# A change to a kernel

A Trainium2 kernel in raw Bass. Each change is traced through the code before it is run; then its result is given, and at the end why.

## The inputs

From the reference program:

~~~python
D_MODEL = 1024
BATCH = 1
SEQ = 512
DEPTH = 2
N_EVEN = (DEPTH + 1) // 2
N_ODD = DEPTH // 2
EPS = 1e-6
S5_WIDTH = D_MODEL // 2
S5_GROUP = 16
S5_GROUPS = S5_WIDTH // S5_GROUP
S5_STATE = 64
HG_WIDTH = D_MODEL - S5_WIDTH
HG_HEAD_DIM = 128
HG_HEADS = HG_WIDTH // HG_HEAD_DIM
HG_CHUNK = 32
EVEN_IN = S5_WIDTH + 4 * HG_WIDTH
HEAD_DIM = 64
N_Q_HEADS = D_MODEL // HEAD_DIM
N_KV_HEADS = max(1, N_Q_HEADS // 8)
GQA_GROUP = N_Q_HEADS // N_KV_HEADS
Q_WIDTH = N_Q_HEADS * HEAD_DIM
KV_WIDTH = N_KV_HEADS * HEAD_DIM
WINDOW = 128
ATT_BLOCK = 128
N_GROUPS = 4
EXPERTS_PER_GROUP = 4
N_EXPERTS = N_GROUPS * EXPERTS_PER_GROUP
TOP_K = 2
D_EXPERT = D_MODEL // 4
kernel_name = "hybrid_s5_hgrn2_swa_hmoe"
~~~

The reference program's inputs, by name, type and shape:

~~~text
x: float32 [1, 512, 1024]
even_mix_norm: float32 [1, 1024]
even_in_proj: float32 [1, 1024, 2560]
s5_lambda_re: float32 [1, 32, 64]
s5_lambda_im: float32 [1, 32, 64]
s5_log_step: float32 [1, 32]
s5_b_re: float32 [1, 32, 64, 16]
s5_b_im: float32 [1, 32, 64, 16]
s5_c_re: float32 [1, 32, 16, 64]
s5_c_im: float32 [1, 32, 16, 64]
s5_d: float32 [1, 512]
s5_glu_w: float32 [1, 512, 512]
hgrn_lower_bounds: float32 [3, 512]
hgrn_o_norm: float32 [1, 128]
even_out_proj: float32 [1, 1024, 1024]
odd_mix_norm: float32 [1, 1024]
odd_wqkv: float32 [1, 1024, 1280]
odd_q_norm: float32 [1, 64]
odd_k_norm: float32 [1, 64]
odd_sinks: float32 [1, 16]
odd_out_proj: float32 [1, 1024, 1024]
moe_norm: float32 [2, 1024]
moe_router_group: float32 [2, 1024, 4]
moe_router_group_bias: float32 [2, 4]
moe_router_expert: float32 [2, 1024, 16]
moe_router_expert_bias: float32 [2, 16]
moe_w_gate: float32 [2, 16, 1024, 256]
moe_w_up: float32 [2, 16, 1024, 256]
moe_w_down: float32 [2, 16, 256, 1024]
~~~

## The kernel

This version passes the check below. Parts that the changes do not touch are left out, as marked.

~~~python
import math
import concourse.bass as bass
from concourse import mybir
from contextlib import ExitStack
P = 128
SEQ, D = 512, 1024
TT, KD = SEQ // P, D // P
PAIRS = 16
STEP = 4
NSTEP = SEQ // STEP
HEADS, CH = 4, 32
NCHUNK = SEQ // CH
NQ, HD, WIN = 16, 64, 128
QW = NQ * HD
NG, EPG = 4, 4
NE = NG * EPG
FE = D // 4
SLOT = 2048
RING = 6
IN_SLOTS, GLU_SLOTS, OUT_SLOTS, EXP_SLOTS, QKV_SLOTS = 10, 1, 4, 3, 5
GLU0 = IN_SLOTS
OUT0 = GLU0 + GLU_SLOTS
EXP0 = [OUT0 + OUT_SLOTS]
QKV0 = EXP0[0] + NE * EXP_SLOTS
OUT1 = QKV0 + QKV_SLOTS
# ... lines 26 to 37 left out
CONST, N_CONST = columns([("ident", 128), ("time", 512), ("dist_first", 256), ("dist", 256), ("chunk_causal", 128),
                          ("chunk_reset", 512), ("before", 128), ("ones", 128), ("iota4", 4), ("row_of", 4 * TT),
                          ("slope", NQ), ("pair_diag", 4)])
# ... lines 41 to 48 stand in the diff
TWO_PI = 6.283185
HELD = OUT_SLOTS + NE * EXP_SLOTS
# ... lines 51 to 58 left out
def trunk(nc, x_d, stream_d, cread_d, const_d, param_d, gains_d, out_d):
    f32, i32 = mybir.dt.float32, mybir.dt.int32
    ALU, ACT, AX = mybir.AluOpType, mybir.ActivationFunctionType, mybir.AxisListType
    ctx = ExitStack()
    with ctx:
        def sb(name, n, dt=f32):
            return ctx.enter_context(nc.sbuf_tensor(name, [P, n], dt))
        def sem(name):
            return ctx.enter_context(nc.semaphore(name))
# ... lines 68 to 82 left out
        row_now, flag32 = sb("row_now", 1, i32), sb("flag32", 2, i32)
        with ExitStack() as plain:
# ... lines 85 to 90 stand in the diff
        sb("kept1", 13312 - 2048 - 2 * SLOT)
        w_hi2, w_lo2 = sb("w_hi2", SLOT, f32r), sb("w_lo2", SLOT, f32r)
        w_hi0, w_lo0 = sb("w_hi0", SLOT, f32r), sb("w_lo0", SLOT, f32r)
        sb("kept2", 22528 - 21504)
        bf16 = mybir.dt.bfloat16
        rank_hot = cut(sb("rank_hot", 2 * TT * P, bf16), 0, 2 * TT, P)
        row_values, weight_values = [sb(name, n * 2 * TT * NE, bf16)[:, :].rearrange("p (k n e) -> p k n e", n=2 * TT, e=NE)
# ... lines 98 to 108 stand in the diff
            return param[:, PARAM[name][0]:PARAM[name][1]]
        x, xs, hT = cut(x_t, 0, TT, D), cut(xs_t, 0, TT, D), cut(hT_t, 0, KD, SEQ)
# ... lines 111 to 113 left out
        uT = cut(arena, 0, 4, 512)
# ... lines 115 to 127 left out
        keep_k = cut(arena, 4608, HEADS, 512)
        qe1, ke2, ke3 = cut(hT_t, 0, HEADS, 512), cut(hT_t, 2048, HEADS, 512), cut(xs_t, 0, HEADS, 512)
        q_masked = [arena[:, 2048:4608], arena[:, 17408:19968]]
        scores = [cut(arena, 19968 + 512 * i, 4, 128) for i in range(2)]
        ke3_tm = [cut(arena, 20992 + 512 * i, 4, 128) for i in range(2)]
        sq0 = arena[:, 21504:21504 + 2048]
# ... lines 134 to 140 stand in the diff
        probsT = [cut(arena, 11904 + 2048 * i, 4, 512) for i in range(2)]
        qn = [arena[:, 21504 + QW * i:21504 + QW * (i + 1)] for i in range(2)]
        xrow = [arena[:, 1024 * i:1024 * (i + 1)] for i in range(2)]
        xT, hidT = cut(arena, 2048, KD, 128), cut(arena, 4608, 2, 128)
# ... lines 145 to 162 left out
        def sm(*dims):
            v = cut(small, at[0], *dims)
            at[0] += math.prod(dims)
            return v
# ... lines 167 to 173 left out
        ossq, ostd = sm(16), sm(16)
        S5_END = at[0]
        w_pair, w_rows, over_weights = sm(2, TT), sm(NE), sm(OVER_TILES)
        ranks, beyond, flag_f = sm(2 * TT), sm(2 * TT), sm(1)
        group_exp, gap4, gap, gate_sum, pair_sum = sm(TT, 4), sm(TT, 4), sm(TT), sm(TT), sm(TT)
        picked_rank, absent = sm(2 * TT, 16), sm(NE)
# ... lines 180 to 186 stand in the diff
        const_rest, param_rest = sem("const_rest"), sem("param_rest")
        x_in = [sem(f"x_in{i}") for i in range(TT)]
        slot_full = [sem(f"slot_full{i}") for i in range(RING)]
        slot_free = sem("slot_free")
        consts_set = sem("consts_set")
        std_done, rstd_done, xs_done = sem("std_done"), sem("rstd_done"), sem("xs_done")
        turned_psum, hT_done = sem("turned_psum"), sem("hT_done")
        turns_done, trig_done, coefs_done, bT_psum, bT_done = (sem("turns_done"), sem("trig_done"), sem("coefs_done"),
                                                               sem("bT_psum"), sem("bT_done"))
        lbsub = sem("lbsub")
# ... lines 197 to 199 left out
        u_psum, u_done, proj_psum, proj_done = sem("u_psum"), sem("u_done"), sem("proj_psum"), sem("proj_done")
        taps_psum, taps_done = sem("taps_psum"), sem("taps_done")
        bu_done, prod_done, state_done = sem("bu_done"), sem("prod_done"), sem("state_done")
        y_used, y_sum, gelu_done, glu_psum, glu_sig, a_done = (sem("y_used"), sem("y_sum"), sem("gelu_done"),
                                                               sem("glu_psum"), sem("glu_sig"), sem("a_done"))
        hg_act, hg_dve, hg_sub, hg_zero = sem("hg_act"), sem("hg_dve"), sem("hg_sub"), sem("hg_zero")
        keep_done, sum_done = sem("keep_done"), sem("sum_done")
        sc_psum, sc_done, ktr_psum, ktm_done, inc_psum, st_done, qm_done, o_psum, o_out = [
            sem(n) for n in ("sc_psum", "sc_done", "ktr_psum", "ktm_done", "inc_psum", "st_done", "qm_done", "o_psum", "o_out")]
        osq_done, ostd_done, on_done, otr_psum = [
            sem(n) for n in ("osq_done", "ostd_done", "on_done", "otr_psum")]
        mix_psum, mix_done = sem("mix_psum"), sem("mix_done")
        left_hi_done, left_lo_done = sem("left_hi_done"), sem("left_lo_done")
# ... lines 213 to 218 stand in the diff
        tok_psum, tok_even, tok_odd = sem("tok_psum"), sem("tok_even"), sem("tok_odd")
        logit_psum, logit_read, gaps_done, exps_done, mask_done, rank_psum, hot_done, list_psum, route_done = [
            sem(n) for n in ("logit_psum", "logit_read", "gaps_done", "exps_done", "mask_done", "rank_psum", "hot_done", "list_psum",
                             "route_done")]
        flags_done, flag_psum, flag_set = sem("flags_done"), sem("flag_psum"), sem("flag_set")
        rows_in, got_row = sem("rows_in"), [sem(f"got_row{i}") for i in range(2)]
        xT_psum, xT_hi_done, xT_done, silu_done, hid_done, hidT_psum, hidT_hi_done, hidT_done, yrow_done = [
            sem(n) for n in ("xT_psum", "xT_hi_done", "xT_done", "silu_done", "hid_done", "hidT_psum", "hidT_hi_done",
                             "hidT_done", "yrow_done")]
        sums_in, weighed, weights_psum = sem("sums_in"), sem("weighed"), sem("weights_psum")
        rows_made, late_in, first_row_in = sem("rows_made"), sem("late_in"), sem("first_row_in")
        stored = [sem(f"stored{i}") for i in range(2)]
        over = [{n: sem(f"over_{n}{layer}") for n in ("hot", "list_psum", "listed", "weights", "row", "xT_psum", "xT", "gate_up",
# ... lines 232 to 234 left out
        def slot(i):
            at = ring_at(i) % RING * SLOT
            return ring[:, at:at + SLOT]
# ... lines 238 to 253 left out
        def _(sp):
            for tt in range(TT):
                sp.dma_start(x[:, tt, :], x_d[tt * P:(tt + 1) * P, :]).then_inc(x_in[tt], 16)
            for j in range(RING):
                sp.dma_start(slot(j), stream_d[j, :, :]).then_inc(slot_full[j], 16)
# ... lines 259 to 261 left out
            for r in range(RING, len(RING_STREAM)):
                i, old = RING_STREAM[r], RING_STREAM[r - RING]
                for layer in range(2):
                    if i == EXP0[layer] + (1, 3)[layer]:
                        sp.wait_ge((qm_done, att_psum)[layer], (HEADS, 8)[layer])
# ... lines 267 to 284 left out
        def _(pool):
            nc.gpsimd.memset(eps_t, EPS).then_inc(consts_set, 1)
            nc.gpsimd.memset(half_pi, math.pi / 2).then_inc(consts_set, 1)
            def exact_exp(out, z, k, r, t):
                ts, tt_ = nc.gpsimd.tensor_scalar, nc.gpsimd.tensor_tensor
# ... lines 290 to 432 left out
            experts(0)
            experts_over(0)
# ... lines 435 to 443 stand in the diff
                nc.gpsimd.tensor_tensor(pr, pr, inverse, ALU.mult).then_inc(p_norm, 1)
            experts(1)
# ... lines 446 to 449 left out
        def _(act):
            act.dma_start(param[:, 0:FIRST_PARAM], param_d[:, 0:FIRST_PARAM]).then_inc(param_in, 16)
            act.dma_start(ident, const_d[:, 0:P]).then_inc(const_in, 16)
            def weights_hi(layer, s):
                i = (OUT0, OUT1)[layer] + s
                full, turn = filled(i)
# ... lines 456 to 464 stand in the diff
                act.activation(std[:, tt:tt + 1], ssq[:, tt:tt + 1], ACT.Sqrt, bias=eps_t, scale=1.0 / D).then_inc(std_done, 1)
            def norm(occ):
                for tt in range(TT + 1):
# ... lines 468 to 470 left out
                    if tt >= 1:
                        act.wait_ge(rstd_done, TT * occ + tt)
                        act.activation(xs[:, tt - 1, :], x[:, tt - 1, :], ACT.Copy, scale=rstd[:, tt - 1:tt]).then_inc(xs_done, 1)
            def expert_hi(layer, m):
# ... lines 475 to 480 left out
                if m == 1:
                    act.wait_ge(mix_psum, 8 * layer + TT + 1)
                if m == 2:
                    act.wait_ge(mix_psum, 8 * layer + 2 * TT)
                if m >= 3:
                    act.wait_ge(w_used, used(layer, m - 3))
                act.activation(w_hi[pair], held_slot(layer, m), ACT.Copy).then_inc(w_hi_done, 1)
            def token_turns(layer):
# ... lines 489 to 492 left out
                for tt in range(TT + 1):
                    if tt >= 1:
# ... lines 495 to 498 left out
                        act.activation(tokT[(tt - 1) % 2][:, 0:4, :], PS[:, 0, :].rearrange("p (a b) -> p a b", b=128),
                                       ACT.Copy).then_inc(tok_even, 1)
                    if tt < TT:
                        act.wait_ge(mix_done, 8 * layer + TT + tt + 1)
# ... lines 503 to 518 left out
            for cb in range(4):
                act.wait_ge(u_psum, cb + 1)
                act.activation(uT[:, cb, :].rearrange("p (s c) -> p s c", c=NSTEP),
                               PS[:, 2 + cb % 2, :].rearrange("p (c s) -> p s c", s=STEP), ACT.Copy).then_inc(u_done, 1)
# ... lines 523 to 587 left out
            def experts(layer):
# ... lines 589 to 597 left out
                def silu(e):
                    act.wait_ge(w_used, used(layer, gate_slot(e) + 1))
                    act.activation(gate_s, PS[:, 2, 0:FE], ACT.Silu).then_inc(silu_done, 1)
                def hidden_his(n):
                    act.wait_ge(hidT_psum, n + 1)
                    act.activation(hid_hi, PS[:, 3, 0:256].rearrange("p (a b) -> p a b", b=128), ACT.Copy).then_inc(hidT_hi_done, 1)
                def result_rows(e):
                    act.wait_ge(w_used, used(layer, down_slot(e)))
                    if layer or e >= 2:
                        act.wait_ge(stored[e % 2], (base // 2 + e // 2) * 16)
                    act.activation(yrow[e % 2], PS[:, 4:6, :].rearrange("p a b -> p (a b)"), ACT.Copy).then_inc(yrow_done, 1)
# ... lines 609 to 629 left out
            def experts_over(layer):
                def body(s):
                    with act.Fori(0, OVER_TILES) as q:
# ... lines 633 to 635 left out
                        act.activation(yrow[0], PS[:, 4:6, :].rearrange("p a b -> p (a b)"), ACT.Copy).then_inc(s["yrow"], 1)
# ... lines 637 to 643 left out
            token_turns(0)
            experts(0)
# ... lines 646 to 659 stand in the diff
            def exps(u):
                pr = probs[u % 2]
                act.wait_ge(m_done, 2 * u + 1)
                for h in range(8):
                    act.activation(pr[:, h, :], pr[:, h, :], ACT.Exp, bias=am[u % 2][:, h:h + 1],
                                   accum_out=aes[u % 2][:, h:h + 1])
                act.activation(ane[u % 2], ane[u % 2], ACT.Exp).then_inc(p_exp, 1)
            def normed_odd(u):
                pr = probs[u % 2]
                act.wait_ge(m_done, 2 * (u + 1))
                for h in range(1, 8, 2):
                    ins = act.activation(pr[:, h, :], pr[:, h, :], ACT.Copy, scale=asum[u % 2][:, h:h + 1])
                ins.then_inc(p_norm_odd, 1)
            def turned_probs(u):
                for b in range(4):
                    act.wait_ge(pt_psum, 4 * u + b + 1)
                    act.activation(probsT[u % 2][:, b, :], PS[:, 5 + b % 2, :], ACT.Copy).then_inc(pt_done, 1)
            def attended_hi(u):
                act.wait_ge(att_psum, u + 1)
                n, jq = u // 2, u % 2
# ... lines 680 to 703 stand in the diff
        @block.vector
        def _(dve):
            V = nc.vector
            def tt_(out, a, b, op):
                return V.tensor_tensor(out, a, b, op)
            def ts(out, a, s1, op0, s2=None, op1=None):
                return V.tensor_scalar(out, a, s1, s2, op0, op1) if op1 is not None else V.tensor_scalar(out, a, s1, None, op0)
            def stt(out, a, s, b, op0, op1):
                return V.scalar_tensor_tensor(out, a, s, b, op0, op1)
            def inverse(occ, tt):
                dve.wait_ge(std_done, TT * occ + tt + 1)
                V.reciprocal(rstd[:, tt:tt + 1], std[:, tt:tt + 1]).then_inc(rstd_done, 1)
# ... lines 716 to 722 left out
            for tt in range(TT + 1):
                if tt < TT:
                    inverse(0, tt)
                if tt >= 1:
# ... lines 727 to 733 stand in the diff
            tt_(t5, li, li, ALU.mult)
            dve.drain()
            tt_(t4, t4, t5, ALU.add)
            dve.drain()
            V.reciprocal(inv_den, t4)
            def expert_lo(layer, m):
                pair = (m + 2) % 3
                dve.wait_ge(w_hi_done, held(layer, m))
                tt_(w_lo[pair], held_slot(layer, m), w_hi[pair], ALU.subtract).then_inc(w_lo_done, 1)
            raw = par("bounds").rearrange("p (a b) -> p a b", b=HEADS)
# ... lines 744 to 747 left out
            tt_(lbexp, raw, lbmax.unsqueeze(1).to_broadcast([P, 3, HEADS]), ALU.subtract).then_inc(lbsub, 1)
# ... lines 749 to 773 left out
            b_re, b_im = (v.rearrange("p (a b) -> p a b", b=32) for v in in_b)
# ... lines 775 to 963 left out
            V.reduce_sum(ossq, sq0.rearrange("p (a b) -> p a b", b=128), AX.X).then_inc(osq_done, 1)
# ... lines 965 to 980 left out
            for b in range(4):
                dve.wait_ge(left_hi_done, b + 1)
                tt_(left_lo[:, 4 + b, :], catT[:, b, :], left_hi[:, b, :], ALU.subtract).then_inc(left_lo_done, 1)
            for h in range(HEADS):
                dve.wait_ge(left_hi_done, 4 + h + 1)
                tt_(left_lo[:, h, :], PS[:, 2 + h % 2, :], left_hi[:, 4 + h, :], ALU.subtract).then_inc(left_lo_done, 1)
            weights_lo(0, 1)
            def residual(layer):
                def second_half(tt):
# ... lines 990 to 993 left out
                    V.tensor_copy(tokT[tt % 2][:, 4:8, :], PS[:, 1, :].rearrange("p (a b) -> p a b", b=128)).then_inc(tok_odd, 1)
                def logits(tt):
                    dve.wait_ge(logit_psum, TT * layer + tt + 1)
                    stt(logit[:, 5 * tt:5 * tt + 5, :], PS[:, 2 + tt % 2, 0:20].rearrange("p (a b) -> p a b", b=4),
                        rstd[:, tt:tt + 1], par(f"bias{layer}").rearrange("p (a b) -> p a b", b=4), ALU.mult, ALU.add)\
# ... lines 999 to 1001 left out
                        dve.wait_ge(param_rest, 16 * (layer + 2))
                    stt(row_tile[tt], x[:, tt, :], rstd[:, tt:tt + 1], gain_row, ALU.mult, ALU.mult).then_inc(rows_made, 1)
# ... lines 1004 to 1010 stand in the diff
                weights_lo(layer, 3)
                expert_lo(layer, 0)
                for tt in range(TT + 2):
                    if tt < TT:
                        add(1, tt)
# ... lines 1016 to 1033 left out
            def route(layer):
# ... lines 1035 to 1060 left out
                tt_(taken, picks[:, 0, :, :], picks[:, 1, :, :], ALU.add).then_inc(mask_done, 1)
# ... lines 1062 to 1106 left out
                V.tensor_copy(flag32[:, 0:1], PS[:, 2, 0:1]).then_inc(flag_set, 1)
            def experts(layer):
# ... lines 1109 to 1116 left out
                def hidden_los(n):
                    dve.wait_ge(hidT_hi_done, n + 1)
                    tt_(hid_lo, PS[:, 3, 0:256].rearrange("p (a b) -> p a b", b=128), hid_hi, ALU.subtract).then_inc(hidT_done, 1)
# ... lines 1120 to 1137 left out
            def experts_over(layer):
                def body(s):
# ... lines 1140 to 1150 left out
                    with dve.Fori(0, OVER_TILES) as q:
                        dve.wait_ge(s["xT_psum"], q + 1)
                        V.tensor_copy(xT, PS[:, 0:2, :].rearrange("p a (b c) -> p (a b) c", c=128)).then_inc(s["xT"], 1)
# ... lines 1154 to 1156 left out
                        V.tensor_copy(hidT, PS[:, 3, 0:256].rearrange("p (a b) -> p a b", b=128)).then_inc(s["hidT"], 1)
# ... lines 1158 to 1162 left out
            for tt in range(TT + 1):
                if tt < TT:
                    inverse(2, tt)
# ... lines 1166 to 1193 stand in the diff
                pr = probs[u % 2]
                if u >= 2 and t == 0:
                    dve.wait_ge(pt_psum, 4 * (u - 1))
                table = con("dist_first") if u < 2 else con("dist")
                dve.wait_ge(s_psum, 2 * u + t + 1)
                for j in (2 * t, 2 * t + 1):
                    for kv in range(2):
                        head = 8 * kv + 4 * (u % 2) + j
                        ins = stt(pr[:, 2 * j + kv, :], table, con("slope")[:, head:head + 1],
                                  PS[:, kv, (j % 2) * 256:(j % 2) * 256 + 256], ALU.mult, ALU.add)
                ins.then_inc(s_biased, 1)
            def most(u):
                dve.drain()
                sink = par("sinks").rearrange("p (v q j) -> p q j v", v=2, q=2)[:, u % 2, :, :]
                m = am[u % 2]
                V.reduce_max(m, probs[u % 2], AX.X)
                dve.drain()
                m2 = m.rearrange("p (j v) -> p j v", v=2)
                tt_(m2, m2, sink, ALU.max)
                dve.drain()
                tt_(ane[u % 2].rearrange("p (j v) -> p j v", v=2), sink, m2, ALU.subtract)
                dve.drain()
                ts(m, m, -1.0, ALU.mult).then_inc(m_done, 1)
            def summed(u):
                dve.wait_ge(p_exp, u + 1)
                tt_(asum[u % 2], aes[u % 2], ane[u % 2], ALU.add)
                dve.drain()
                V.reciprocal(asum[u % 2], asum[u % 2]).then_inc(m_done, 1)
            def attended(u):
                n, jq = u // 2, u % 2
# ... lines 1224 to 1252 stand in the diff
            experts_over(1)
        @block.tensor
        def _(pe):
            mm = nc.tensor.matmul
# ... lines 1257 to 1260 left out
            pending = [0]
            def give(ins):
                if pending[0]:
                    ins.then_inc(slot_free, pending[0])
                    pending[0] = 0
# ... lines 1266 to 1401 left out
            def head_increments(h):
                pe.wait_ge(ktm_done, h + 1)
                if h == 0:
                    pe.wait_ge(y_sum, 4)
                    pe.wait_ge(proj_done, PAIRS)
# ... lines 1407 to 1446 left out
            for h in range(HEADS):
                pe.wait_ge(on_done, h + 1)
                if h >= 2:
                    pe.wait_ge(left_lo_done, 4 + h - 1)
                for blk in range(4):
                    m = slice(blk * 128, blk * 128 + 128)
                    ins = T(PS[:, 2 + h % 2, m], o_all[:, h, m], ident)
# ... lines 1454 to 1460 stand in the diff
                    for b in range(2):
                        if c >= 1:
# ... lines 1463 to 1469 left out
                def logits(tt):
                    w = par(f"router{layer}").rearrange("p (k n) -> p k n", n=20)
                    pe.wait_ge(tok_even, TT * layer + tt + 1)
                    pe.wait_ge(tok_odd, TT * layer + tt + 1)
                    if TT * layer + tt >= 2:
                        pe.wait_ge(logit_read, TT * layer + tt - 1)
# ... lines 1476 to 1505 stand in the diff
                            logits(tt - 2)
            def route(layer):
                pe.wait_ge(mask_done, layer + 1)
                mm(PS[:, 3, 0:64], con("before"), taken.rearrange("p t e -> p (t e)"), start=True, stop=False)
# ... lines 1510 to 1516 left out
                mm(PS[:, 2, 0:1], con("ones"), flag_f, start=True, stop=True).then_inc(flag_psum, 1)
# ... lines 1518 to 1527 left out
            def experts(layer):
# ... lines 1529 to 1536 left out
                def gate_up(half, e):
# ... lines 1538 to 1543 left out
                    pe.wait_ge(w_lo_done, held(layer, m))
                    pair = (m + 2) % 3
                    for q in range(4):
                        k = 4 * half + q
                        hi, lo = row_hi[e % 2][:, k, :], row_lo[e % 2][:, k, :]
# ... lines 1549 to 1551 left out
                    ins.then_inc(w_used, 1)
# ... lines 1553 to 1559 left out
                def down(e):
# ... lines 1561 to 1565 left out
                    pe.wait_ge(w_lo_done, held(layer, m))
# ... lines 1567 to 1573 left out
                    ins.then_inc(w_used, 1)
# ... lines 1575 to 1586 left out
            def experts_over(layer):
                def body(s):
# ... lines 1589 to 1592 left out
                    with pe.Fori(0, NE) as e:
                        for r in range(OVER // P):
# ... lines 1595 to 1610 left out
                            for half in range(2):
                                for k in range(2):
                                    at = 2 * SLOT + k * D + half * 512
# ... lines 1614 to 1620 stand in the diff
            turn_tile(1, 0)
# ... lines 1622 to 1629 stand in the diff
                        full(QKV0 + 2 * part + k // 4)
# ... lines 1631 to 1641 stand in the diff
                    pe.wait_ge(pt_done, 4 * (2 * tt - 1))
                for g in range(3):
                    if g == 2:
                        pe.wait_ge(qT_done, 3 * tt + 1)
                    for j in range(4 if g < 2 else 1):
                        src = qn[tt % 2][:, (4 * g + j) * 128:(4 * g + j) * 128 + 128] if g < 2 else kn[:, tt, :]
                        ins = T(PS[:, 5 + g % 2, j * 128:j * 128 + 128], src, ident)
                        if g == 0 and j == 0:
                            give(ins)
                    ins.then_inc(qtr_psum, 1)
            def att_scores(u, t):
                n, jq = u // 2, u % 2
                if t == 0 and jq == 0:
                    pe.wait_ge(qT_done, 3 * n + 3)
                if u + t:
                    pe.wait_ge(s_biased, 2 * u + t)
                for j in (2 * t, 2 * t + 1):
                    for kv in range(2):
                        d = slice(64 * kv, 64 * kv + 64)
                        ins = mm(PS[:, kv, (j % 2) * 256:(j % 2) * 256 + 256],
                                 qT1[d, 4 * jq + j, n * 128:n * 128 + 128], kT1[d, n * 128:n * 128 + 256],
                                 start=True, stop=True, tile_position=(64 * kv, 0))
                ins.then_inc(s_psum, 1)
            def attend(u):
                n = u // 2
                if u % 2 and n + 1 < TT:
                    pe.wait_ge(qT_done, 3 * n + 6)
                for b in range(4):
                    pe.wait_ge((p_norm, p_norm_odd)[b // 2], u + 1)
                    if 4 * u + b >= 2:
                        pe.wait_ge(pt_done, 4 * u + b - 1)
                    kv, kb = b // 2, b % 2
                    for j in range(4):
                        ins = T(PS[:, 5 + b % 2, j * 128:j * 128 + 128], probs[u % 2][:, 2 * j + kv, kb * 128:kb * 128 + 128], ident)
                    ins.then_inc(pt_psum, 1)
                if u >= 1:
                    pe.wait_ge(left_lo_done, 8 + u)
                for b in range(4):
                    pe.wait_ge(pt_done, 4 * u + b + 1)
                    ins = mm(PS[:, 7, :], vpad[:, n + b % 2, b // 2, :], probsT[u % 2][:, b, :], start=b == 0, stop=b == 3)
                ins.then_inc(att_psum, 1)
            whole, low, high = range(KD), range(4), range(4, KD)
            for part in range(3):
                project(0, part, whole)
# ... lines 1686 to 1710 stand in the diff
def laid_out(i):
    import numpy as np
    f = {k: np.asarray(v) for k, v in i.items()}
    def rows(w, k):
        return w.reshape(k, P, -1).transpose(1, 0, 2)
# ... lines 1716 to 1733 left out
    for layer in range(2):
# ... lines 1735 to 1740 left out
    def setp(name, v):
        a, b = PARAM[name]
        param[:, a:b] = v.reshape(P, -1) if v.ndim > 1 else v[None, :]
    for n, g in enumerate((f["even_mix_norm"][0], f["moe_norm"][0], f["odd_mix_norm"][0], f["moe_norm"][1])):
        setp(f"gain{n}", g.reshape(KD, P).T)
    for layer in range(2):
# ... lines 1747 to 1752 left out
    for name in ("b_re", "b_im"):
        b = f["s5_" + name][0].reshape(PAIRS, 2, 64, 16)
        v = np.zeros((2, 64, PAIRS, 2, 16), np.float32)
        for g in range(2):
            v[g, :, :, g, :] = b[:, g].transpose(1, 0, 2)
        setp(name, v.reshape(P, -1))
# ... lines 1759 to 1766 stand in the diff
        c = f[name][0].reshape(PAIRS, 2, 16, 64)
        for pair in range(PAIRS):
            for g in range(2):
                cread[g, :, ri, pair, g, :] = c[pair, g].T
    cread = cread.reshape(P, -1)
# ... lines 1772 to 1807 left out
~~~

## The check

Each version is built for the chip and then run in the instruction-level simulator with its race detector on. The run must end, and the outputs must be finite and agree with the reference within bounds. A version can fail by a data race, a semaphore race, a deadlock, NaN or inf, wrong values, a read of memory that it has not written, or a refusal by the build. The simulator fills memory that was never written with NaN and refuses most reads of bytes that still belong to an earlier tile. The race detector takes semaphore waits and drains, with what follows from them, as order. Queue order serves between TensorE's matmuls and transposes, except in the row-tile case below; on another engine it does not order a compute instruction's write after an earlier compute instruction's read, whatever the distance. It also counts as data races, when nothing orders them, two engines on one PSUM bank and 32-partition quadrant, reads included; two matmuls from different row tiles of one tiling mode into one bank and quadrant; and two Pool instructions in which different Q7 cores both read or both write the same 16 partitions, the cores being counted from each operand's start partition. A wait on an engine's compute instruction covers its earlier compute instructions. Most reads of SBUF or PSUM bytes last written under another tensor's name are refused, padding included.

## Change 1, to the kernel above

~~~diff
--- before.py
+++ after.py
@@ -41,8 +41,8 @@
 PARAM, N_PARAM = columns([("gain0", KD), ("gain1", KD), ("gain2", KD), ("gain3", KD), ("lam_re", PAIRS),
                           ("lam_im", PAIRS), ("log_step", PAIRS), ("d_skip", 4), ("bounds", 3 * HEADS),
                           ("router0", KD * 20), ("router1", KD * 20), ("bias0", 20), ("bias1", 20),
-                          ("b_re", PAIRS * 32), ("b_im", PAIRS * 32), ("o_gain", 128), ("q_gain", HD),
-                          ("k_gain", HD), ("sinks", NQ)])
+                          ("b_re", PAIRS * 32), ("b_im", PAIRS * 32), ("o_gain", 128), ("q_gain", 1),
+                          ("k_gain", 1), ("sinks", NQ)])
 FIRST_PARAM = PARAM["router0"][0]
 MAGIC = 1.5 * 2.0 ** 23
 MAGIC12 = 1.5 * 2.0 ** 11
@@ -85,6 +85,12 @@
             xs_t, hT_t, arena = [plain.enter_context(nc.sbuf_tensor(name, [P, n], f32))
                                  for name, n in (("xs", TT * D), ("hT", KD * SEQ), ("arena", 23552))]
         f32r = mybir.dt.float32r
+        with ExitStack() as odd:
+            for name, n in (("odd0", 2 * 4096 + 11904),):
+                odd.enter_context(nc.sbuf_tensor(name, [P, n], f32))
+            odd_lo = odd.enter_context(nc.sbuf_tensor("odd_lo", [P, SLOT], f32r))[:, :]
+            odd.enter_context(nc.sbuf_tensor("odd1", [P, 21504 - 11904 - SLOT], f32))
+            odd_hi = odd.enter_context(nc.sbuf_tensor("odd_hi", [P, SLOT], f32r))[:, :]
         left_hi, left_lo = cut(sb("left_hi", KD * SEQ, f32r), 0, KD, 512), cut(sb("left_lo", KD * SEQ, f32r), 0, KD, 512)
         sb("kept0", 2048)
         w_hi1, w_lo1 = sb("w_hi1", SLOT, f32r), sb("w_lo1", SLOT, f32r)
@@ -98,11 +104,17 @@
                                      for name, n in (("row_values", 2), ("weight_values", 3))]
         w_split = sb("w_split", 3 * 2 * TT, bf16)
         w_hi, w_lo = [w_hi0[:, :], w_hi1[:, :], w_hi2[:, :]], [w_lo0[:, :], w_lo1[:, :], w_lo2[:, :]]
+        def out_hi(layer, s):
+            return odd_hi if layer and s == 1 else w_hi[s % 2]
+        def out_lo(layer, s):
+            return odd_lo if layer and s == 1 else w_lo[s % 2]
         left_flat = left_hi.rearrange("p k n -> p (k n)")
         row_hi, row_lo = [[cut(left_flat, 1024 * (2 * i + j), KD, 128) for j in range(2)] for i in range(2)]
         low_flat = left_lo.rearrange("p k n -> p (k n)")
         hid_hi, hid_lo = [cut(low_flat, 2560 + 256 * i, 2, 128) for i in range(2)]
         PS = ctx.enter_context(nc.psum_tensor("PS", [P, 8, 512], f32))
+        def mixed(layer, half, tt):
+            return PS[:, 4 + tt if half or not layer else (2, 3, 4, 1)[tt], :]
         def con(name):
             return const[:, CONST[name][0]:CONST[name][1]]
         def par(name):
@@ -134,7 +146,7 @@
         state = [cut(arena, 0, 15, 128), cut(xs_t, 2048, 15, 128)]
         o_all = qe1
         decay = cut(small, 1000, HEADS, NCHUNK)
-        sq1 = arena[:, 0:QW]
+        sq1 = arena[:, 0:QW + 128]
         kn, vpad = cut(arena, 1280, TT, 128), cut(arena, 1792, 5, 2, 128)
         qT1, kT1 = cut(arena, 3072, 8, 512), arena[:, 7168:7168 + 640]
         probs = [cut(arena, 7808 + 2048 * i, 8, 256) for i in range(2)]
@@ -180,7 +192,7 @@
         assert at[0] <= 1000, at[0]
         at[0] = S5_END
         qss, qstd = sm(18), sm(18)
-        kq_gain = sm(HD)
+        kq_gain = sm(1)
         am, ane, aes, asum = [sm(8) for _ in range(2)], [sm(8) for _ in range(2)], [sm(8) for _ in range(2)], [sm(8) for _ in range(2)]
         assert at[0] <= 1000
         const_in, param_in, cread_in = sem("const_in"), sem("param_in"), sem("cread_in")
@@ -213,6 +225,7 @@
         w_hi_done, w_lo_done, w_used = sem("w_hi_done"), sem("w_lo_done"), sem("w_used")
         at_zero, qkv_psum, sqa_done, qstd_s, qkn_done, ss_a = [
             sem(n) for n in ("at_zero", "qkv_psum", "sqa_done", "qstd_s", "qkn_done", "ss_a")]
+        raw_done = sem("raw_done")
         qtr_psum, qT_done = sem("qtr_psum"), sem("qT_done")
         s_psum, s_biased, m_done, p_exp, p_norm, p_norm_odd, pt_psum, pt_done, att_psum, att_done = [
             sem(n) for n in ("s_psum", "s_biased", "m_done", "p_exp", "p_norm", "p_norm_odd", "pt_psum", "pt_done", "att_psum", "att_done")]
@@ -435,9 +448,10 @@
             pool.wait_ge(x_in[TT - 1], 32)
             nc.gpsimd.memset(kT1[:, 0:128], 0.0)
             nc.gpsimd.memset(vpad, 0.0).then_inc(at_zero, 1)
-            pool.wait_ge(w_hi_done, HELD + 1)
-            nc.gpsimd.tensor_tensor(w_lo[0], slot(OUT1), w_hi[0], ALU.subtract).then_inc(w_lo_done, 1)
             for u in range(8):
+                if u == 4:
+                    pool.wait_ge(w_hi_done, HELD + 1)
+                    nc.gpsimd.tensor_tensor(w_lo[0], slot(OUT1), w_hi[0], ALU.subtract).then_inc(w_lo_done, 1)
                 pool.wait_ge(m_done, 2 * (u + 1))
                 pr = probs[u % 2].rearrange("p (j v) k -> p j v k", v=2)[:, :, 0, :]
                 inverse = asum[u % 2].rearrange("p (j v) -> p j v", v=2)[:, :, 0:1].to_broadcast([P, 4, 256])
@@ -456,9 +470,11 @@
                 act.wait_ge(full, 16 * turn)
                 if s == 2:
                     act.wait_ge(w_used, used(layer, -1))
+                if layer and s == 1:
+                    act.wait_ge(qtr_psum, 3 * TT)
                 if s == 3:
                     act.wait_ge(mix_psum, 8 * layer + TT)
-                act.activation(w_hi[s % 2], slot(i), ACT.Copy).then_inc(w_hi_done, 1)
+                act.activation(out_hi(layer, s), slot(i), ACT.Copy).then_inc(w_hi_done, 1)
             def deviation(occ, tt, squares):
                 act.activation(squares, x[:, tt, :], ACT.Square, accum_out=ssq[:, tt:tt + 1])
                 act.drain()
@@ -646,14 +662,15 @@
             experts_over(0)
             load_sums()
             norm(2)
-            def squares(tt):
-                act.wait_ge(qkv_psum, tt + 1)
-                if tt:
+            def squares(tt, part):
+                act.wait_ge(qkv_psum, 3 * tt + part + 1)
+                if tt and part == 0:
                     act.wait_ge(ss_a, tt)
-                act.activation(sq1, PS[:, 2:4, :].rearrange("p a b -> p (a b)"), ACT.Square)
-                act.activation(arena[:, 1024:1152], PS[:, 4, 0:128], ACT.Square).then_inc(sqa_done, 1)
-                act.activation(vpad[:, 1 + tt, 0, 0:64], PS[:, 4, 128:192], ACT.Copy)
-                act.activation(vpad[:, 1 + tt, 1, 64:128], PS[:, 4, 192:256], ACT.Copy)
+                if part == 2:
+                    act.activation(vpad[:, 1 + tt, 0, 0:64], PS[:, 4, 128:192], ACT.Copy)
+                    act.activation(vpad[:, 1 + tt, 1, 64:128], PS[:, 4, 192:256], ACT.Copy)
+                n = 512 if part < 2 else 128
+                act.activation(sq1[:, 512 * part:512 * part + n], PS[:, 2 + part, 0:n], ACT.Square).then_inc(sqa_done, 1)
             def head_deviation(tt):
                 act.wait_ge(ss_a, tt + 1)
                 act.activation(qstd, qss, ACT.Sqrt, bias=eps_t, scale=1.0 / HD).then_inc(qstd_s, 1)
@@ -680,24 +697,44 @@
                 act.activation(left_hi[:, 4 * jq:4 * jq + 4, n * 128:n * 128 + 128],
                                PS[:, 7, :].rearrange("p (a b) -> p a b", b=128), ACT.Copy).then_inc(att_done, 1)
             act.wait_ge(at_zero, 1)
-            squares(0)
+            for part in range(3):
+                squares(0, part)
             head_deviation(0)
-            weights_hi(1, 0)
-            exps(0)
-            normed_odd(0)
-            for u in range(8):
-                tt = u // 2 + 1
-                if u % 2 == 0 and tt < TT:
-                    squares(tt)
-                turned_probs(u)
-                if u % 2 == 0 and tt < TT:
-                    head_deviation(tt)
-                if u < 7:
-                    exps(u + 1)
-                attended_hi(u)
-                if u < 7:
-                    normed_odd(u + 1)
-            weights_hi(1, 1)
+            for n in range(TT):
+                a, b, more = 2 * n, 2 * n + 1, n + 1 < TT
+                if n == TT - 1:
+                    weights_hi(1, 1)
+                if n:
+                    normed_odd(a - 1)
+                if more:
+                    squares(n + 1, 0)
+                if n:
+                    turned_probs(a - 1)
+                if n == 0:
+                    squares(1, 1)
+                exps(a)
+                if n:
+                    attended_hi(a - 1)
+                if n == 0:
+                    squares(1, 2)
+                normed_odd(a)
+                if n == 1:
+                    weights_hi(1, 0)
+                if 0 < n < TT - 1:
+                    squares(n + 1, 1)
+                    squares(n + 1, 2)
+                if more:
+                    head_deviation(n + 1)
+                turned_probs(a)
+                if n < TT - 1:
+                    attended_hi(a)
+                    exps(b)
+                else:
+                    exps(b)
+                    attended_hi(a)
+            normed_odd(7)
+            turned_probs(7)
+            attended_hi(7)
             token_turns(1)
             experts(1)
             experts_over(1)
@@ -727,7 +764,7 @@
                     scaled(0, tt - 1)
             def weights_lo(layer, s):
                 dve.wait_ge(w_hi_done, HELD * layer + s + 1)
-                tt_(w_lo[s % 2], slot((OUT0, OUT1)[layer] + s), w_hi[s % 2], ALU.subtract).then_inc(w_lo_done, 1)
+                tt_(out_lo(layer, s), slot((OUT0, OUT1)[layer] + s), out_hi(layer, s), ALU.subtract).then_inc(w_lo_done, 1)
             lr, li = par("lam_re"), par("lam_im")
             t4, t5 = s5tmp[4:6]
             tt_(t4, lr, lr, ALU.mult)
@@ -1004,7 +1041,7 @@
                 def add(half, tt):
                     dve.wait_ge(mix_psum, 8 * layer + TT * half + tt + 1)
                     xv = x[:, tt, half * 512:half * 512 + 512]
-                    tt_(xv, xv, PS[:, 4 + tt, :], ALU.add).then_inc(mix_done, 1)
+                    tt_(xv, xv, mixed(layer, half, tt), ALU.add).then_inc(mix_done, 1)
                 weights_lo(layer, 2)
                 for tt in range(TT):
                     add(0, tt)
@@ -1166,28 +1203,29 @@
                 if tt >= 1:
                     scaled(1, tt - 1)
             ts(kq_gain, par("q_gain"), HD ** -0.5, ALU.mult)
+            dve.drain()
+            tt_(kq_gain, kq_gain, par("k_gain"), ALU.mult)
+            def raw(tt, part):
+                dve.wait_ge(sqa_done, 3 * tt + part + 1)
+                out = qn[tt % 2][:, 512 * part:512 * part + 512] if part < 2 else kn[:, tt, :]
+                V.tensor_copy(out, PS[:, 2 + part, 0:512 if part < 2 else 128]).then_inc(raw_done, 1)
+            def head_sums(tt):
+                V.reduce_sum(qss, sq1.rearrange("p (a b) -> p a b", b=HD), AX.X).then_inc(ss_a, 1)
             def normed_heads(tt):
-                dve.wait_ge(sqa_done, tt + 1)
-                V.reduce_sum(qss, arena[:, 0:1152].rearrange("p (a b) -> p a b", b=HD), AX.X).then_inc(ss_a, 1)
                 dve.wait_ge(qstd_s, tt + 1)
                 V.reciprocal(qstd, qstd)
                 dve.drain()
                 qv = qn[tt % 2].rearrange("p (a b) -> p a b", b=HD)
-                tt_(qv, PS[:, 2:4, :].rearrange("p a (c d) -> p (a c) d", d=HD),
-                    qstd[:, 0:16].unsqueeze(2).to_broadcast([P, 16, HD]), ALU.mult)
+                tt_(qv, qv, qstd[:, 0:16].unsqueeze(2).to_broadcast([P, 16, HD]), ALU.mult)
                 kv = kn[:, tt, :].rearrange("p (a b) -> p a b", b=HD)
-                tt_(kv, PS[:, 4, 0:128].rearrange("p (c d) -> p c d", d=HD),
-                    qstd[:, 16:18].unsqueeze(2).to_broadcast([P, 2, HD]), ALU.mult)
-                dve.drain()
-                tt_(qv, qv, kq_gain.unsqueeze(1).to_broadcast([P, 16, HD]), ALU.mult)
-                tt_(kv, kv, par("k_gain").unsqueeze(1).to_broadcast([P, 2, HD]), ALU.mult).then_inc(qkn_done, 1)
+                tt_(kv, kv, qstd[:, 16:18].unsqueeze(2).to_broadcast([P, 2, HD]), ALU.mult).then_inc(qkn_done, 1)
             def heads_out(tt):
                 m = slice(tt * 128, tt * 128 + 128)
                 for g in range(3):
                     dve.wait_ge(qtr_psum, 3 * tt + g + 1)
                     if g < 2:
-                        V.tensor_copy(qT1[:, 4 * g:4 * g + 4, m], PS[:, 5 + g, :].rearrange("p (a b) -> p a b", b=128))\
-                            .then_inc(qT_done, 1)
+                        ts(qT1[:, 4 * g:4 * g + 4, m], PS[:, 5 + g, :].rearrange("p (a b) -> p a b", b=128), kq_gain[:, 0:1],
+                           ALU.mult).then_inc(qT_done, 1)
                     else:
                         V.tensor_copy(kT1[:, 128 + tt * 128:256 + tt * 128], PS[:, 5, 0:128]).then_inc(qT_done, 1)
             def biased(u, t):
@@ -1224,29 +1262,46 @@
                 dve.wait_ge(att_done, u + 1)
                 tt_(left_lo[:, 4 * jq:4 * jq + 4, n * 128:n * 128 + 128], PS[:, 7, :].rearrange("p (a b) -> p a b", b=128),
                     left_hi[:, 4 * jq:4 * jq + 4, n * 128:n * 128 + 128], ALU.subtract).then_inc(left_lo_done, 1)
+            for part in range(3):
+                raw(0, part)
+            head_sums(0)
             normed_heads(0)
-            for u in range(8):
-                tt = u // 2
-                if u % 2 == 0:
-                    if u:
-                        summed(u - 1)
-                    heads_out(tt)
-                    if u:
-                        attended(u - 2)
-                    biased(u, 0)
+            for n in range(TT):
+                a, b, more = 2 * n, 2 * n + 1, n + 1 < TT
+                heads_out(n)
+                biased(a, 0)
+                if n:
+                    summed(a - 1)
+                biased(a, 1)
+                if n:
+                    attended(a - 2)
+                most(a)
+                if more:
+                    raw(n + 1, 0)
+                if n in (0, TT - 1):
+                    if more:
+                        raw(n + 1, 1)
+                    biased(b, 0)
+                    summed(a)
+                    if n:
+                        attended(a - 1)
                 else:
-                    biased(u, 0)
-                    summed(u - 1)
-                    if u >= 2:
-                        attended(u - 2)
-                biased(u, 1)
-                most(u)
-                if u % 2 and tt + 1 < TT:
-                    normed_heads(tt + 1)
+                    summed(a)
+                    attended(a - 1)
+                    raw(n + 1, 1)
+                    biased(b, 0)
+                if more:
+                    raw(n + 1, 2)
+                    head_sums(n + 1)
+                biased(b, 1)
+                if more:
+                    normed_heads(n + 1)
+                most(b)
+            dve.wait_ge(att_psum, 7)
+            weights_lo(1, 1)
             summed(7)
             attended(6)
             attended(7)
-            weights_lo(1, 1)
             residual(1)
             route(1)
             experts(1)
@@ -1454,7 +1509,21 @@
                     if blk == 0:
                         give(ins)
                 ins.then_inc(otr_psum, 1)
-            def out_proj(layer, lo_place, lefts):
+            def products(layer, s, tt):
+                m = slice(tt * 128, tt * 128 + 128)
+                for q in range(4):
+                    k = 4 * (s % 2) + q
+                    hi, lo = left_hi[:, k, m], left_lo[:, k if layer else (k + 4) % KD, m]
+                    w = [v(layer, s)[:, q * 512:q * 512 + 512] for v in (out_hi, out_lo)]
+                    for n, (a, b) in enumerate(((hi, w[0]), (hi, w[1]), (lo, w[0]))):
+                        ins = mm(mixed(layer, s // 2, tt), a, b, start=k == 0 and n == 0, stop=k == KD - 1 and n == 2)
+                        if q == 0 and n == 0:
+                            give(ins)
+                if s % 2:
+                    ins.then_inc(mix_psum, 1)
+                if s == 0 and tt == TT - 1:
+                    ins.then_inc(w_used, 1)
+            def out_proj(layer):
                 def turn_tokens(tt):
                     c = TT * layer + tt
                     pe.wait_ge(mix_done, 8 * layer + TT + tt + 1)
@@ -1476,30 +1545,19 @@
                     for k in range(KD):
                         ins = mm(PS[:, 2 + tt % 2, 0:20], tokT[tt % 2][:, k, :], w[:, k, :], start=k == 0, stop=k == KD - 1)
                     ins.then_inc(logit_psum, 1)
-                def products(s, tt):
-                    m = slice(tt * 128, tt * 128 + 128)
-                    for q in range(4):
-                        k = 4 * (s % 2) + q
-                        hi, lo = left_hi[:, k, m], left_lo[:, lo_place[k], m]
-                        w = [v[s % 2][:, q * 512:q * 512 + 512] for v in (w_hi, w_lo)]
-                        for n, (a, b) in enumerate(((hi, w[0]), (hi, w[1]), (lo, w[0]))):
-                            ins = mm(PS[:, 4 + tt, :], a, b, start=k == 0 and n == 0, stop=k == KD - 1 and n == 2)
-                            if q == 0 and n == 0:
-                                give(ins)
-                    return ins
-                for s in range(OUT_SLOTS):
-                    if s < 2:
-                        pe.wait_ge(left_lo_done, lefts[s])
+                if layer == 0:
+                    for s in range(2):
+                        pe.wait_ge(left_lo_done, 4 * s + 4)
+                        pe.wait_ge(w_lo_done, s + 1)
+                        for tt in range(TT):
+                            products(0, s, tt)
+                for s in range(2, OUT_SLOTS):
                     pe.wait_ge(w_lo_done, HELD * layer + s + 1)
                     for tt in range(TT + 2 if s == 3 else TT):
                         if tt < TT:
                             if s == 2:
-                                pe.wait_ge(mix_done, 8 * layer + tt + 1)
-                            ins = products(s, tt)
-                            if s % 2:
-                                ins.then_inc(mix_psum, 1)
-                            if s == 0 and tt == TT - 1:
-                                ins.then_inc(w_used, 1)
+                                pe.wait_ge(mix_done, 8 * layer + max(tt + 1, 3 * layer))
+                            products(layer, s, tt)
                         if s == 3 and 1 <= tt <= TT:
                             turn_tokens(tt - 1)
                         if s == 3 and tt >= 2:
@@ -1614,7 +1672,7 @@
                                     ins = mm(PS[:, 4 + half, :], hidT[:, k, :], over_w[:, at:at + 512], start=k == 0, stop=k == 1)
                             ins.then_inc(s["y_psum"], 1)
                 if_over(pe, layer, body)
-            out_proj(0, [(k + 4) % KD for k in range(KD)], (4, 8))
+            out_proj(0)
             route(0)
             experts(0)
             experts_over(0)
@@ -1622,8 +1680,8 @@
             def project(tt, part, ks):
                 if part == 0 and 0 in ks:
                     pe.wait_ge(hT_done, 2 * TT + 2 * tt + 2)
-                    if tt:
-                        pe.wait_ge(qkn_done, tt)
+                if tt and 0 in ks:
+                    pe.wait_ge(raw_done, 3 * (tt - 1) + part + 1)
                 n = 512 if part < 2 else 256
                 for k in ks:
                     if tt == 0 and (k == 0 or k == 4 and part < 2):
@@ -1631,11 +1689,13 @@
                     w = k512(QKV0 + 2 * part + k // 4)[:, k % 4, :] if part < 2 else \
                         slot(QKV0 + 4).rearrange("p (k n) -> p k n", n=256)[:, k, :]
                     ins = mm(PS[:, 2 + part, 0:n], hT[:, k, tt * 128:tt * 128 + 128], w, start=k == 0, stop=k == KD - 1)
-                    if tt == 3 and part < 2 and k % 4 == 3:
+                    if k == 0:
+                        give(ins)
+                    if tt == TT - 1 and part < 2 and k == 3:
                         ins.then_inc(slot_free, 1)
-                if part == 2:
+                if KD - 1 in ks:
                     ins.then_inc(qkv_psum, 1)
-                    pending[0] = 1 if tt == 3 else 0
+                    pending[0] = 1 if tt == TT - 1 else 0
             def turn_heads(tt):
                 pe.wait_ge(qkn_done, tt + 1)
                 if tt:
@@ -1686,25 +1746,57 @@
             for t in range(1, TT):
                 turn_tile(1, t)
             pe.wait_ge(hT_done, 4 * TT)
-            for tt in range(TT):
-                more = tt + 1 < TT
-                if more:
-                    project(tt + 1, 0, low)
-                turn_heads(tt)
-                if tt:
-                    attend(2 * tt - 1)
-                att_scores(2 * tt, 0)
-                if more:
-                    project(tt + 1, 0, high)
-                att_scores(2 * tt, 1)
-                if more:
-                    project(tt + 1, 1, whole)
-                    project(tt + 1, 2, whole)
-                att_scores(2 * tt + 1, 0)
-                att_scores(2 * tt + 1, 1)
-                attend(2 * tt)
+            def out_first(tt):
+                if tt == 0:
+                    pe.wait_ge(w_lo_done, HELD + 1)
+                if tt == TT - 1:
+                    pe.wait_ge(s_biased, 16)
+                pe.wait_ge(left_lo_done, 8 + 2 * tt + 1)
+                products(1, 0, tt)
+            def out_second(tt):
+                if tt == 0:
+                    pe.wait_ge(w_lo_done, HELD + 2)
+                pe.wait_ge(left_lo_done, 8 + 2 * tt + 2)
+                products(1, 1, tt)
+            project(1, 0, whole)
+            turn_heads(0)
+            att_scores(0, 0)
+            project(1, 1, low)
+            att_scores(0, 1)
+            project(1, 1, high)
+            att_scores(1, 0)
+            project(1, 2, whole)
+            att_scores(1, 1)
+            attend(0)
+            for n in range(1, TT - 1):
+                turn_heads(n)
+                att_scores(2 * n, 0)
+                project(n + 1, 0, low)
+                att_scores(2 * n, 1)
+                project(n + 1, 0, high)
+                attend(2 * n - 1)
+                project(n + 1, 1, whole)
+                att_scores(2 * n + 1, 0)
+                project(n + 1, 2, whole)
+                att_scores(2 * n + 1, 1)
+                attend(2 * n)
+            turn_heads(3)
+            att_scores(6, 0)
+            out_first(0)
+            att_scores(6, 1)
+            out_first(1)
+            attend(5)
+            att_scores(7, 0)
+            out_first(2)
+            att_scores(7, 1)
+            attend(6)
+            out_second(0)
+            out_second(1)
             attend(7)
-            out_proj(1, list(range(KD)), (16, 16))
+            out_first(3)
+            out_second(2)
+            out_second(3)
+            out_proj(1)
             route(1)
             experts(1)
             experts_over(1)
@@ -1759,8 +1851,8 @@
     setp("d_skip", f["s5_d"][0].reshape(4, P).T)
     setp("bounds", f["hgrn_lower_bounds"].reshape(3, HEADS, P).transpose(2, 0, 1))
     setp("o_gain", f["hgrn_o_norm"][0])
-    setp("q_gain", f["odd_q_norm"][0])
-    setp("k_gain", f["odd_k_norm"][0])
+    setp("q_gain", np.tile(f["odd_q_norm"][0], 2).reshape(P, 1))
+    setp("k_gain", np.tile(f["odd_k_norm"][0], 2).reshape(P, 1))
     setp("sinks", f["odd_sinks"][0])
     cread = np.zeros((2, 64, 2, PAIRS, 2, 16), np.float32)
     for ri, name in enumerate(("s5_c_re", "s5_c_im")):
~~~

### Trace

1. Hunks in order.
- PARAM: q_gain and k_gain shrink from 64 columns to 1.
- Overlay `odd`: odd_lo and odd_hi in f32r, over the freed arena.
- out_hi/out_lo select those tensors for layer 1, s=1. `mixed` gives layer 1 half 0 banks 2, 3, 4, 1.
- sq1 widens to 1152; kq_gain becomes sm(1); semaphore raw_done is new.
- Pool: the subtraction into w_lo[0] moves to u==4.
- ACT: weights_hi gets a qtr_psum wait; squares splits into parts; the attention loop is reordered.
- DVE: raw, head_sums, in-place normed_heads, gain in heads_out, reordered loop, earlier weights_lo(1,1).
- PE: products is hoisted, out_proj is cut, project uses raw_done, and the schedule interleaves out_first/out_second.
- Host: gains tiled twice to [P,1].

2. Addresses of the overlay. odd0 takes 4096+4096+11904 columns, so odd_lo is arena 11904..13952, exactly probsT[0]. odd1 is 21504-11904-2048=7552, so odd_hi is 21504..23552, exactly qn[0] and qn[1]. The ordinary w_hi1/w_lo1 at 2048..6144 lie over vpad and qT1, which explains the alternate place. Both new tensors are written and read under their own names.

3. Can ACT overwrite qn too early? `act.wait_ge(qtr_psum, 3 * TT)` is 12, met by the last group of turn_heads(3), the final reader of qn. The DVE writes precede qkn_done 4, which turn_heads(3) awaits. Closed.

4. Can DVE overwrite probsT[0] too early? Its last reader is attend(6), whose att_psum is 7, and `dve.wait_ge(att_psum, 7)` stands before weights_lo(1,1). ACT's turned_probs(7) writes 13952..16000, next to odd_lo without touching it. Later w_hi2 (13312..15360) does overlap odd_lo. weights_hi(1,3) waits mix_psum 12, after products(1,1,3). The place of expert_hi(1,0) is left out, though DVE's matching order puts expert_lo(layer,0) after weights_lo(layer,3).

5. Two engines increment w_lo_done: can a wait for 53 be met by DVE? HELD=52. DVE's increment needs att_psum 7, hence attend(6), hence p_norm 7; Pool incremented w_lo_done before p_norm 5. Pool gives 53 and DVE 54, ordered. w_hi_done also goes s=0 (ACT n=1), then s=1 (n=3).

6. Projection banks. qkv_psum counts 3tt+part+1, squares waits for it, and sqa_done counts the same. On part 2 the two vpad copies precede the Square that increments, so sqa_done covers them. raw waits `3 * tt + part + 1`, reads the bank, and increments raw_done. project(1,0) waits 1, (1,1) waits 2, (1,2) waits 3; project(3,2) waits 9. PE, ACT and DVE never share banks 2..4 at once.

7. sq1, qss, qstd. squares(tt,0) waits ss_a tt, so head_sums(tt-1) has read all 1152 columns. ACT's rewrite of qstd waits ss_a tt+1, issued on DVE after normed_heads(tt-1). In-place qn: raw writes, then reciprocal and `dve.drain()`, then the multiply. raw(n+1) rewrites qn[(n+1)%2] after heads_out(n-1) saw the qtr_psum that followed qkn_done. Ordered.

8. Gains. Each transposed 128-row tile holds two heads of 64, and np.tile(…,2) matches the partitions. The q·k sum carries gq·gk/8 on the q side only, so K without gain is right. kq_gain has a drain before its second write and later drains before heads_out; a [P,1] scalar with a PSUM input is legal for VectorE.

9. First trips. DVE: raw 0..2, head_sums, normed_heads(0), heads_out(0), biased(0,0), biased(0,1), most(0), then raw(1,0), raw(1,1) needing sqa_done 4 and 5. ACT gives both before exps(0). PE gives qkv_psum 4, and 5 after s_biased 1. DVE biased(1,0), then summed(0) needs p_exp 1 from exps(0). ACT squares(1,2) needs project(1,2), behind att_scores(1,0) with s_biased 2. head_deviation(1) needs ss_a 2; attend(0) needs s_biased 3 passed before it. No cycle.

10. Middle trip n=1. PE: turn_heads(1) needs pt_done 4; att_scores(2,1) needs s_biased 5; attend(1) needs left_lo_done 9 from attended(0), which comes before most(2). ACT's exps(2) wants m_done 5 and precedes attended_hi(1). DVE summed(2) precedes attended(1). Then raw(2,1) needs qkv_psum 8, after attend(1). biased(3,0) needs pt_psum 8. All run; n=2 repeats this. m_done stays in the order most(u), summed(u).

11. Last trip. ACT weights_hi(1,1) needs slot OUT1+1. slot_free gets QKV0 at k==3 of project(3,0), then one pending at project(3,1) k=0, one at k=3, one at project(3,2), one at turn_heads(3): five, as before. attend(5) needs left_lo_done 13, attended(4). att_scores(7,0) follows, biased(7,0), summed(6), attended(5) give 14. attend(6) then gives att_psum 7, weights_lo(1,1) gives 54, out_second(0) runs. attend(7) needs 15 from attended(6); out_second(3) needs 16 from attended(7). No operand is awaited from behind.

12. The mixed banks: is each free? Banks 2, 3, 4 were read by raw(3,·), covered by qkn_done 4 in turn_heads(3). Bank 1 holds scores until `pe.wait_ge(s_biased, 16)` in out_first(3). Half 1 uses bank 4 for tt=0, which holds half 0 of tt=2; `max(tt + 1, 3 * layer)` waits mix_done 11. Banks 5, 6 were read before pt_done 32, bank 7 before left_lo_done 16. turn_tokens writes 0/1 after mix_done 13.

13. Accumulation: one group per bank, start at k=0, stop at k=7, no other start in that bank between out_first and out_second. The PSUM page of the Trainium skill says a first_mm clears only its own bank and quadrants, so scores and transposes elsewhere do no harm.

14. probsT[u%2] rewrite: turned_probs(u) follows attended_hi(u-2) in every branch, 7 after 5 included. w_used for s==0 falls on products(1,0,3), the last reader of w_hi[0]. Layer 0 keeps its waits 4, 8 and w_lo_done 1, 2. left_lo writes tile n of hT's bytes, which project(n) has finished.

15. SP's load gated by att_psum 8 has its destination left out; if it lay over odd_lo it would race, which the printed lines do not show.

16. The forecast is a pass. The riskiest access is DVE's write of odd_lo over probsT[0], closed by `dve.wait_ge(att_psum, 7)`. The residual doubt is a data race in the left-out reuse of the arena while products(1,1,·) still read odd_lo.

Verdict before the run: it passes the check (chance of passing: 77 in 100).

### Result

The version passed the check. It also gave the right result on a Trainium2 chip.

## Why change 1 passed

A near version failed with a data race:

~~~text
PsumBankConflict: PSUM bank conflict (core 0): DVE READ(PS) and the earlier Activation READ(PS) both use PSUM bank 2, partitions 0-31, and nothing orders them: the earlier instruction is Activation instruction #249 and engine DVE is only synchronized with Activation instructions through #248.
Prior Instruction I-1748 : ACT Activation wait:S[qkv_psum]>=1 out=[dt.float32@arena_set:[[23552, 128], [1, 512]]] in=[dt.float32@PS_set+1024:[[4096, 128], [1, 512]], 0, 1, 0] func=ActivationFunctionType.Square  update:S[sqa_done]++1
[cut]
~~~

From that version to this one:

~~~diff
--- before.py
+++ after.py
@@ -711,9 +711,10 @@
                 if n:
                     turned_probs(a - 1)
+                if n == 0:
+                    squares(1, 1)
                 exps(a)
                 if n:
                     attended_hi(a - 1)
                 if n == 0:
-                    squares(1, 1)
                     squares(1, 2)
                 normed_odd(a)
@@ -1206,9 +1207,8 @@
             tt_(kq_gain, kq_gain, par("k_gain"), ALU.mult)
             def raw(tt, part):
-                dve.wait_ge(qkv_psum, 3 * tt + part + 1)
+                dve.wait_ge(sqa_done, 3 * tt + part + 1)
                 out = qn[tt % 2][:, 512 * part:512 * part + 512] if part < 2 else kn[:, tt, :]
                 V.tensor_copy(out, PS[:, 2 + part, 0:512 if part < 2 else 128]).then_inc(raw_done, 1)
             def head_sums(tt):
-                dve.wait_ge(sqa_done, 3 * tt + 3)
                 V.reduce_sum(qss, sq1.rearrange("p (a b) -> p a b", b=HD), AX.X).then_inc(ss_a, 1)
             def normed_heads(tt):
@@ -1683,5 +1683,4 @@
                 if tt and 0 in ks:
                     pe.wait_ge(raw_done, 3 * (tt - 1) + part + 1)
-                    pe.wait_ge(sqa_done, 3 * (tt - 1) + part + 1)
                 n = 512 if part < 2 else 256
                 for k in ks:
~~~

Both ACT and DVE read each fresh projection bank, as they did before the change; now they do so part by part: ACT squares `PS[:, 2 + part, 0:n]`, and DVE, which used to read the banks in `normed_heads`, copies the same columns out in `raw`. Both only read, yet two engines reading one bank and 32-partition quadrant at once conflict. The check states this rule, and the PSUM page includes reads against reads.

The line that keeps it right is `dve.wait_ge(sqa_done, 3 * tt + part + 1)`. The Square in `squares` increments `sqa_done`. For part 2 it comes after both vpad copies, so the wait covers all ACT reads of bank 4.

In the near version `raw` waited only on `qkv_psum`, the matmul's signal that ACT also awaits. The message names DVE READ(PS) and an Activation Square with `qkv_psum>=1`, at offset 1024, bank 2. That is `squares(0, 0)`. It does not print the DVE instruction, likely `raw(0, 0)`.

With the new wait, `raw_done` also implies that ACT has finished, so `project` needs only `pe.wait_ge(raw_done, 3 * (tt - 1) + part + 1)` before it refills the bank. For tile 1 part 0 that is `raw_done` 1, which follows `sqa_done` 1.

The trace in hindsight. The forecast was right. Step 6 decided it: `sqa_done` orders DVE after ACT on banks 2 to 4, with the vpad copies placed before the increment, and this is the order the near version lacked. Step 16 ranked the write of odd_lo as the riskiest access instead; its wait, `att_psum` 7 from attend(6), recounts correctly. Step 4 rested on the left-out place of expert_hi(1,0) and on DVE's matching order. Step 15 left open the destination of SP's load; the pass reports no race there in the simulator, and the chip run gave the right result.

To carry over. When a change adds or moves a second engine's read of a PSUM bank, check that one reader waits on the other's completion and not merely on the matmul's, and that the writer's refill wait covers both.
